# A change to a kernel

A Trainium2 kernel in raw Bass. Each change is traced through the code before it is run; then its result is given, and at the end why.

## The inputs

From the reference program:

~~~python
D_MODEL = 1024
BATCH = 1
SEQ = 1024
DEPTH = 1
DEC_BATCH = 8
DEC_SEQ = 8
PAST_LEN = 2048
PAGE_SIZE = 128
N_HEADS = 8
N_KV_HEADS = 2
REP = N_HEADS // N_KV_HEADS
HEAD_DIM = 64
ATTN_WIDTH = N_HEADS * HEAD_DIM
KV_WIDTH = N_KV_HEADS * HEAD_DIM
WINDOW = 128
ATTN_BLOCK = WINDOW
ROT_DIM = HEAD_DIM // 4
ROPE_THETA = 500000.0
NEG_INF = -1e30
SSM_WIDTH = D_MODEL - ATTN_WIDTH
SSM_GROUP = 16
N_SSM_GROUPS = SSM_WIDTH // SSM_GROUP
SSM_STATE = 64
IN_WIDTH = ATTN_WIDTH + 2 * KV_WIDTH + SSM_WIDTH
PEER_HEADS = 8
N_KEYS = 128
N_EXPERTS = N_KEYS * N_KEYS
PEER_TOPK = 16
PEER_QDIM = 256
PEER_HALF = PEER_QDIM // 2
PEER_CHUNK = 128
RMS_EPS = 1e-5
kernel_name = 'hymba_swa_s5_peer_step'
~~~

The reference program's inputs, by name, type and shape:

~~~text
x_prompt: float32 [1, 1024, 1024]
x_sample: float32 [8, 8, 1024]
cache_k: float32 [1, 8, 128, 2, 64]
cache_v: float32 [1, 8, 128, 2, 64]
state_ssm_re: float32 [1, 8, 32, 64]
state_ssm_im: float32 [1, 8, 32, 64]
norm_mix: float32 [1, 1024]
w_in: float32 [1, 1024, 1280]
b_in: float32 [1, 1280]
attn_sinks: float32 [1, 8]
ssm_lam_re: float32 [1, 32, 64]
ssm_lam_im: float32 [1, 32, 64]
ssm_log_step: float32 [1, 32]
ssm_b_re: float32 [1, 32, 64, 16]
ssm_b_im: float32 [1, 32, 64, 16]
ssm_c_re: float32 [1, 32, 16, 64]
ssm_c_im: float32 [1, 32, 16, 64]
ssm_d: float32 [1, 512]
ssm_w_glu: float32 [1, 512, 512]
ssm_b_glu: float32 [1, 512]
norm_attn_out: float32 [1, 512]
norm_ssm_out: float32 [1, 512]
w_out: float32 [1, 1024, 1024]
norm_ffn: float32 [1, 1024]
peer_w_query: float32 [1, 1024, 2048]
peer_sub_keys: float32 [1, 8, 2, 128, 128]
peer_u: float32 [1, 16384, 1024]
peer_v: float32 [1, 16384, 1024]
norm_final: float32 [1024]
~~~

## The kernel

This version passes the check below. Parts that the changes do not touch are left out, as marked.

~~~python
from contextlib import ExitStack
import concourse.bass as bass
import numpy as np
from concourse import mybir
F32 = mybir.dt.float32
U32 = mybir.dt.uint32
ALU = mybir.AluOpType
ACT = mybir.ActivationFunctionType
AX = mybir.AxisListType
P = 128
D = 1024
KD = D // P
SEQ, NB, DEC = 1024, 8, 8
NS_ROWS = NB * DEC
PT = SEQ // P
ROWS_PAD = (PT + 1) * P
assert 2 * NS_ROWS == P
PAST = 2048
HEADS, KV, REP, HD = 8, 2, 4, 64
AW = HEADS * HD
W = 128
ROT = HD // 4
HALF = ROT // 2
SW = D - AW
GRP, CH, ST = 32, 16, 64
assert PT % 2 == 0
PAIRS = GRP // 2
L = 8
CK = SEQ // L
NC = CK + NB
IN_W = AW + 2 * KV * HD + SW
U_COL = AW + 2 * KV * HD
EH, KEYS, TOPK, QH = 8, 128, 16, 128
EPS = 1e-5
NEG = float(np.float32(-1e30))
SCALE = HD ** -0.5
# ... lines 37 to 41 left out
class Count:
    def __init__(self, sem, step=1):
        self.sem, self.step = sem, step
        self.first = 2 if step == 1 else 1
    def prime(self, eng):
        assert self.step == 1
        eng.sem_inc(self.sem, 1)
    def mark(self, ins):
        ins.then_inc(self.sem, 16 if self.step >= 16 else 1)
    def of(self, eng, t):
        if isinstance(t, int) and t + self.first <= 0:
            return
        eng.wait_ge(self.sem, (t + self.first) * self.step)
    def held(self, eng, t):
        self.of(eng, t)
        eng.nop(nofuse=True)
class Steps:
    def __init__(self, sem):
        self.sem, self.n = sem, 0
    def mark(self, ins):
        self.n += 1
        ins.then_inc(self.sem, 1)
        return self.n
    def chain(self, eng, ins):
        self.mark(ins)
        eng.wait_ge(self.sem, self.n)
class Core:
    def __init__(self, nc, ctx, sems):
        self.nc, self.ctx, self.sems = nc, ctx, sems
    def sb(self, name, shape, dt=F32):
        return self.ctx.enter_context(self.nc.sbuf_tensor(name, shape, dt))
    def ps(self, name, shape):
        return self.ctx.enter_context(self.nc.psum_tensor(name, shape, F32))
    def sem(self, name):
        self.sems.append(self.nc.alloc_semaphore(name=name))
        return self.sems[-1]
    def count(self, name, step=1):
        return Count(self.sem(name), step)
    def steps(self, name):
        return Steps(self.sem(name))
# ... lines 82 to 84 left out
def mix_tokens(nc, sems, a, s, shared):
    with ExitStack() as ctx:
        c = Core(nc, ctx, sems)
        w_in = c.sb("w_in", [P, KD, IN_W])
        w_top, g_attn, ident, half = shared.w_top, shared.g_attn, shared.ident, shared.half
        b_in = c.sb("b_in", [P, IN_W])
        g_mix = c.sb("g_mix", [P, KD])
        sink = c.sb("sink", [P, HEADS])
        xt = c.sb("xt", [P, 2, D])
        xk = c.sb("xk", [P, 2, D])
        rope = c.sb("rope", [P, 2, 2 * HALF])
        mask = c.sb("mask", [P, 2, 2 * W])
        xs = c.sb("xs", [P, D])
        xT = c.sb("xT", [P, KD, P])
        pj = c.sb("pj", [P, 2, IN_W])
        rt = c.sb("rt", [P, 4, HEADS + KV, HALF])
# ... lines 101 to 103 left out
        sc = c.sb("sc", [P, HEADS, 2 * W])
        pr = c.sb("pr", [P, HEADS, 2 * W])
        ptr = c.sb("ptr", [P, 2 * HEADS, P])
        at = c.sb("at", [P, AW])
        at2 = c.sb("at2", [P, AW])
        aT = c.sb("aT", [P, AW // P, P])
        small = c.sb("small_a", [P, 8, HEADS])
        stat = c.sb("stat_a", [P, 8])
        mx, nm, sd, es, rs, den, rden = (small[:, i, :] for i in range(7))
        ssx, msx, rsx, ssa, msa, rsa = (stat[:, i:i + 1] for i in range(6))
        PJ = c.ps("PJ", [P, 3, 512])
        SC = c.ps("SC", [P, 4, 2, 2 * W])
# ... lines 116 to 122 stand in the diff
        tables_in, xk_in = c.count("tables_in", 32), c.count("xk_in", 16)
        u_out = c.count("u_out", 16)
        x1_out = c.count("x1_out", 16)
        names = ("ssx_done rsx_done xs_done x_turned xT_done projected pj_done roped v_kept qk_turned "
                 "qkT_done scored maxed shifted probs_done p_turned ptr_act ptr_dve weighed at_done "
                 "ssa_done rsa_done at2_done a_turned aT_done mixed x1_done msx_done msa_done rope_mul "
# ... lines 129 to 131 left out
        W_COLS = ((0, 512), (512, U_COL), (U_COL, IN_W))
        def x_is_in(eng, t, p):
            eng.wait_ge(x_in[p], (t - p + 2) * 8)
        def steps(eng, step):
            step(0, 0, first=True)
            with eng.Fori(0, PT // 2 - 1) as i:
# ... lines 138 to 140 left out
        with nc.Block() as block:
            @block.sync
            def _(sp):
# ... lines 144 to 146 left out
                def load_tables(t, p):
# ... lines 148 to 150 left out
                    tables_in.mark(sp.dma_start(mask[:, p, :], a["mask"][bass.ts(t, P), :]))
# ... lines 152 to 157 left out
                def store_u(t, p):
                    k["pj_done"].held(sp, t)
                    u_out.held(sp, t - 1)
                    u_out.mark(sp.dma_start(s["u"][bass.ts(t, P), :], pj[:, p, U_COL:]))
# ... lines 162 to 169 left out
                        load_residual(t + 1, 1 - p)
                    store_u(t + 1, 1 - p)
                load_x(0, 0)
                load_x(1, 1)
                sp.dma_start(ident[:], a["ident"]).then_inc(weights, 16)
                sp.dma_start(g_mix[:], a["g_mix"]).then_inc(weights, 16)
# ... lines 176 to 189 stand in the diff
                sp.dma_start(a["new_v_prompt"], pj[:, 1, AW + KV * HD:U_COL]).then_inc(kept, 16)
                sp.dma_start(s["pj"], pj[0:NS_ROWS, 0, 0:U_COL]).then_inc(kept, 16)
                store_x1(PT - 1, 1)
                sp.wait_ge(kept, 16 * 3)
                x1_out.held(sp, PT - 1)
                u_out.held(sp, PT)
            @block.gpsimd
            def _(pool):
                for n in ("roped", "rsx_done", "msx_done", "v_kept", "rsa_done", "msa_done", "rope_mul"):
                    k[n].prime(pool)
                def rstd(t, src, ms, out, width, ready, mid, done):
                    ready.held(pool, t)
                    mid.mark(pool.tensor_scalar(ms, src, 1.0 / width, EPS, ALU.mult, ALU.add))
                    mid.held(pool, t)
                    done.mark(pool.tensor_tensor(out, ms, half[:], ALU.pow))
                def rstd_x(t):
                    k["xs_done"].held(pool, t - 1)
                    rstd(t, ssx, msx, rsx, D, k["ssx_done"], k["msx_done"], k["rsx_done"])
                def rstd_a(t):
                    rstd(t, ssa, msa, rsa, AW, k["ssa_done"], k["msa_done"], k["rsa_done"])
                def rotate(t, p):
                    heads = pj[:, p, 0:AW + KV * HD].rearrange("p (h d) -> p h d", d=HD)
                    x1, x2 = heads[:, :, 0:HALF], heads[:, :, HALF:ROT]
                    cos = bcast(rope[:, p, 0:HALF], HEADS + KV, 1)
                    sin = bcast(rope[:, p, HALF:], HEADS + KV, 1)
# ... lines 215 to 224 left out
                def step(t, p, first=False, last=False):
# ... lines 226 to 228 left out
                    k["v_kept"].mark(pool.tensor_copy(vb[:, p, :], pj[:, p, AW + KV * HD:U_COL]))
# ... lines 230 to 234 left out
                pool.wait_ge(weights, 16 * N_W)
# ... lines 236 to 274 left out
            def _(dve):
# ... lines 276 to 291 left out
                def take_projection(t, p):
# ... lines 293 to 295 left out
                    for b, (lo, hi) in enumerate(W_COLS):
                        ins = nc.vector.tensor_tensor(pj[:, p, lo:hi], PJ[:, b, 0:hi - lo], b_in[:, lo:hi], ALU.add)
                    k["pj_done"].mark(ins)
                def divide(t):
# ... lines 300 to 302 left out
                    k["at_done"].mark(nc.vector.tensor_tensor(
                        at[:].rearrange("p (h d) -> p h d", d=HD), X[:].rearrange("p (h d) -> p h d", d=HD),
                        bcast(rden, HD, 2), ALU.mult))
                    k["at_done"].of(dve, t)
                    k["a_turned"].of(dve, t - 1)
                    k["ssa_done"].mark(nc.vector.tensor_tensor_reduce(at2[:], at[:], at[:], 1.0, 0.0,
                                                                      ALU.mult, ALU.add, ssa))
                def normalise_out(t):
                    k["ssa_done"].of(dve, t)
                    k["rsa_done"].of(dve, t)
                    k["at2_done"].mark(nc.vector.tensor_scalar(at2[:], at[:], rsa, None, ALU.mult))
# ... lines 314 to 325 left out
                def step(t, p, first=False, last=False):
# ... lines 327 to 337 left out
                    for h in range(HEADS):
                        ins = nc.vector.tensor_tensor_reduce(
                            sc[:, h, :], SC[:, h // 2, h % 2, :], mask[:, p, :], SCALE, sink[:, h:h + 1],
# ... lines 341 to 344 left out
                    k["shifted"].mark(nc.vector.tensor_tensor(sd, sink[:], mx, ALU.subtract))
# ... lines 346 to 358 left out
                dve.wait_ge(weights, 16 * N_W)
# ... lines 360 to 362 left out
                dve.wait_ge(late, 16 * 3)
# ... lines 364 to 369 left out
            def _(pe):
# ... lines 371 to 375 left out
                    for j in range(KD):
                        ins = nc.tensor.transpose(PJ[:, j // 4, (j % 4) * P:(j % 4 + 1) * P],
                                                  xs[:, j * P:(j + 1) * P], ident[:])
                    k["x_turned"].mark(ins)
                def project(t):
                    k["xT_done"].of(pe, t)
# ... lines 382 to 388 stand in the diff
                            ins = nc.tensor.matmul(PJ[:, b, 0:hi - lo], xT[:, j, :], w_in[:, j, lo:hi],
                                                   start=(j == 0), stop=(j == KD - 1))
                    k["projected"].mark(ins)
                def turn_out(t):
                    k["at2_done"].of(pe, t)
                    for j in range(AW // P):
                        ins = nc.tensor.transpose(X[:, j * P:(j + 1) * P], at2[:, j * P:(j + 1) * P], ident[:])
                    k["a_turned"].mark(ins)
                def mix(t):
                    k["aT_done"].of(pe, t)
                    for b in range(2):
                        for j in range(AW // P):
                            ins = nc.tensor.matmul(PJ[:, b, :], aT[:, j, :], w_top[:, j, 512 * b:512 * b + 512],
                                                   start=(j == 0), stop=(j == AW // P - 1))
                    k["mixed"].mark(ins)
                def step(t, p, first=False, last=False):
# ... lines 405 to 407 left out
                    for r in range(REP):
                        nc.tensor.transpose(QK[:, r * P:(r + 1) * P], pj[:, p, r * P:(r + 1) * P], ident[:])
                    k["qk_turned"].mark(nc.tensor.transpose(
                        QK[:, 512:512 + P], pj[:, p, AW:AW + KV * HD], ident[:]))
# ... lines 412 to 415 left out
                    for h in range(HEADS):
                        g, r = divmod(h, REP)
                        ins = nc.tensor.matmul(SC[:, h // 2, h % 2, :], qT[g * HD:(g + 1) * HD, r, :],
                                               kT[g * HD:(g + 1) * HD, :, :].rearrange("p a n -> p (a n)"),
# ... lines 420 to 427 left out
                    for h in range(HEADS):
                        for w in range(2):
                            n = 2 * h + w
                            ins = nc.tensor.transpose(SCf[:, n * P:(n + 1) * P], pr[:, h, w * W:(w + 1) * W], ident[:])
# ... lines 432 to 436 left out
                    for h in range(HEADS):
                        g = h // REP
                        for w in range(2):
                            ins = nc.tensor.matmul(X[:, h * HD:(h + 1) * HD], ptr[:, 2 * h + w, :],
                                                   vb[:, w, g * HD:(g + 1) * HD], start=(w == 0), stop=(w == 1))
                    k["weighed"].mark(ins)
                pe.wait_ge(weights, 16 * N_W)
                turn_x(0)
                project(0)
                pe.wait_ge(late, 16 * 3)
# ... lines 447 to 450 left out
class Once:
    def __init__(self, core, phase):
        self.core, self.phase, self.sems = core, phase, {}
    def __getitem__(self, name):
        if name not in self.sems:
            self.sems[name] = self.core.sem(f"{self.phase}_{name}")
        return self.sems[name]
def mix_samples(nc, sems, a, s, shared):
    with ExitStack() as ctx:
        c = Core(nc, ctx, sems)
# ... lines 461 to 472 stand in the diff
        pr = c.sb("pr_s", [P, 4, NK])
        ptb = c.sb("ptb", [P, 4, P])
        ptn = c.sb("ptn", [DEC, 4, P])
        small = c.sb("small_s", [P, 8, 4])
        stat = c.sb("stat_s", [P, 4])
        oS = c.sb("o_s", [P, 4, HD])
        at = c.sb("at_s", [R, AW])
        at2 = c.sb("at2_s", [R, AW])
        aT = c.sb("aT_s", [P, AW // P, R])
        mx, nm, sd, es, rs, den, rden = (small[:, i, :] for i in range(7))
        ss, ms, rstd = (stat[0:R, i:i + 1] for i in range(3))
        TR = c.ps("TR", [P, 512])
        KB = c.ps("KB", [P, NB, P])
        SS = c.ps("SS", [P, KV, 512])
# ... lines 487 to 514 stand in the diff
                sp.wait_ge(stores, 16 * 6)
            @block.gpsimd
            def _(pool):
                pool.wait_ge(ev["ss"], 1)
                pool.tensor_scalar(ms, ss, 1.0 / AW, EPS, ALU.mult, ALU.add).then_inc(ev["ms"], 1)
                pool.wait_ge(ev["ms"], 1)
                pool.tensor_tensor(rstd, ms, half[0:R, :], ALU.pow).then_inc(ev["rstd"], 1)
            @block.scalar
            def _(act):
                act.wait_ge(ev["q_turned"], 1)
                nc.scalar.activation(qT[:], TR[:, 0:REP * R].rearrange("p (r b i) -> p b r i", r=REP, i=DEC), ACT.Copy)
                nc.scalar.activation(kT[:, :, W:NK], TR[:, REP * R:5 * R].rearrange("p (b i) -> p b i", i=DEC),
                                     ACT.Copy).then_inc(ev["qT"], 1)
                act.wait_ge(ev["shifted"], 1)
                for n in range(4):
                    nc.scalar.activation(pr[:, n, :], sc[:, n, :], ACT.Exp, bias=nm[:, n:n + 1], accum_out=rs[:, n:n + 1])
                nc.scalar.activation(es, sd, ACT.Exp).then_inc(ev["probs"], 1)
                act.wait_ge(ev["p_turned"], 1)
                nc.scalar.activation(ptb[:].rearrange("p n m -> p (n m)"), KB[:, 0:4, :].rearrange("p n m -> p (n m)"),
# ... lines 534 to 544 stand in the diff
                        n = 2 * g + hf
                        ins = nc.vector.tensor_tensor_reduce(
                            sc[:, n, :], SS[:, g, hf * NK:(hf + 1) * NK], mask[:], SCALE, sink[:, g:g + 1],
                            ALU.add, ALU.max, mx[:, n:n + 1])
                ins.then_inc(ev["maxed"], 1)
                dve.wait_ge(ev["maxed"], 1)
                nc.vector.tensor_scalar(nm, mx, -1.0, None, ALU.mult)
                nc.vector.tensor_tensor(sd.rearrange("p (g f) -> p g f", g=KV), bcast(sink[:], 2, 2),
                                        mx.rearrange("p (g f) -> p g f", g=KV), ALU.subtract).then_inc(ev["shifted"], 1)
# ... lines 554 to 559 left out
                nc.vector.tensor_tensor(oS[:], PO[:, 0, 0:4 * HD].rearrange("p (n d) -> p n d", d=HD),
                                        bcast(rden, HD, 2), ALU.mult).then_inc(ev["o_done"], 1)
                dve.wait_ge(back_in, 16 * NB * KV)
                nc.vector.tensor_tensor_reduce(at2[:], at[:], at[:], 1.0, 0.0, ALU.mult, ALU.add, ss).then_inc(ev["ss"], 1)
                dve.wait_ge(ev["ss"], 1)
                dve.wait_ge(ev["rstd"], 1)
                nc.vector.tensor_scalar(at2[:], at[:], rstd, None, ALU.mult).then_inc(ev["at2"], 1)
                dve.wait_ge(ev["a_turned"], 1)
                nc.vector.tensor_tensor(aT[:], TR[:, 0:4 * R].rearrange("p (k n) -> p k n", n=R), bcast(g_attn[:], R, 2),
                                        ALU.mult).then_inc(ev["aT"], 1)
                dve.wait_ge(ev["mixed"], 1)
                for b in range(2):
                    row = xr[:, 512 * b:512 * b + 512]
                    ins = nc.vector.tensor_tensor(row, PO[0:R, b, :], row, ALU.add)
                ins.then_inc(ev["x1"], 1)
            @block.tensor
            def _(pe):
                pe.wait_ge(qkv_in, 16)
# ... lines 578 to 584 stand in the diff
                pe.wait_ge(ev["qT"], 1)
                pe.wait_ge(ev["kT"], 1)
                for g in range(KV):
                    for b in range(NB):
                        row = 32 * (b % 4)
                        ins = nc.tensor.matmul(SS[row:row + 32, g, (b // 4) * NK:(b // 4 + 1) * NK],
                                               qT[g * HD:(g + 1) * HD, b].rearrange("p r i -> p (r i)"),
                                               kT[g * HD:(g + 1) * HD, b, :], start=True, stop=True)
                ins.then_inc(ev["scored"], 1)
                pe.wait_ge(ev["probs"], 1)
                for n in range(4):
                    nc.tensor.transpose(KB[:, n, :], pr[:, n, 0:W], ident[:])
                for n in range(4):
                    ins = nc.tensor.transpose(KB[0:DEC, 4 + n, :], pr[:, n, W:NK], ident[:])
                ins.then_inc(ev["p_turned"], 1)
                pe.wait_ge(ev["ptb"], 1)
                pe.wait_ge(ev["ptn"], 1)
                for b in range(NB):
                    for g in range(KV):
                        n, row = 2 * g + b // 4, 32 * (b % 4)
                        out = PO[row:row + 32, 0, n * HD:(n + 1) * HD]
                        nc.tensor.matmul(out, ptb[:, n, row:row + 32], vc[:, b, g * HD:(g + 1) * HD], start=True, stop=False)
                        ins = nc.tensor.matmul(out, ptn[:, n, row:row + 32], vn[:, b, g * HD:(g + 1) * HD],
                                               start=False, stop=True)
                ins.then_inc(ev["weighed"], 1)
                pe.wait_ge(ev["at2"], 1)
                for j in range(AW // P):
                    ins = nc.tensor.transpose(TR[:, j * R:(j + 1) * R], at2[:, j * P:(j + 1) * P], ident[0:R, 0:R])
                ins.then_inc(ev["a_turned"], 1)
                pe.wait_ge(ev["aT"], 1)
                for b in range(2):
                    for j in range(AW // P):
                        ins = nc.tensor.matmul(PO[0:R, b, :], aT[:, j, :], w_top[:, j, 512 * b:512 * b + 512],
                                               start=(j == 0), stop=(j == AW // P - 1))
# ... lines 619 to 624 stand in the diff
        self.half = c.sb("minus_half", [P, 1])
def run_ssm(nc, sems, a, s):
    with ExitStack() as ctx:
        c = Core(nc, ctx, sems)
        ident = c.sb("ident_c", [P, P])
        U2 = c.sb("U2", [P, L * SW])
        U2g = c.sb("U2g", [P, GRP * L * CH])
        Us = c.sb("Us", [NB, GRP, L, CH])
# ... lines 633 to 650 left out
        h0 = [c.sb(f"h0_{x}", [P, PAIRS, NB]) for x in "ri"]
        HS = [c.sb(f"HS_{x}", [P, PAIRS, NB]) for x in "ri"]
# ... lines 653 to 658 left out
        ev = Once(c, "m")
        dv, ac, pl = c.steps("dve_steps"), c.steps("act_steps"), c.steps("pool_steps")
        loads, u_in, us_in, toe, stores = (c.sem(n) for n in ("loads_m", "u_in", "us_in", "toe_in", "stores_m"))
        copied = c.sem("bu_copied")
        y_copied = c.sem("y_copied")
        def tell(eng, name):
            eng.sem_inc(ev[name], 1)
        def mul(eng, st, dst, x, y, t1, t2, part, neg=False):
            if part == 0:
                eng.tensor_tensor(t1, x[0], y[0], ALU.mult)
                st.chain(eng, eng.tensor_tensor(t2, x[1], y[1], ALU.mult))
                st.chain(eng, eng.tensor_tensor(dst, t1, t2, ALU.subtract))
                return
            eng.tensor_tensor(t1, x[0], y[1], ALU.mult)
            st.chain(eng, eng.tensor_tensor(t2, x[1], y[0], ALU.mult))
            if neg:
                st.chain(eng, eng.scalar_tensor_tensor(dst, t1, -1.0, t2, ALU.mult, ALU.subtract))
            else:
                st.chain(eng, eng.tensor_tensor(dst, t1, t2, ALU.add))
        def reduce_angle(eng, st, r, k, x, quarter):
            st.chain(eng, eng.tensor_scalar(k, x, 1.0 / TWO_PI, 0.25 if quarter else 0.0, ALU.mult, ALU.add))
            st.chain(eng, eng.tensor_scalar(k, k, ROUND, None, ALU.add))
            st.chain(eng, eng.tensor_scalar(k, k, ROUND, None, ALU.subtract))
            st.chain(eng, eng.scalar_tensor_tensor(r, k, -PI_HI, x, ALU.mult, ALU.add))
            st.chain(eng, eng.scalar_tensor_tensor(r, k, -PI_LO, r, ALU.mult, ALU.add))
            if quarter:
                st.chain(eng, eng.tensor_scalar(r, r, float(np.float32(np.pi / 2)), None, ALU.add))
            st.chain(eng, eng.tensor_scalar(r, r, PI_MAX, -PI_MAX, ALU.min, ALU.max))
        with nc.Block() as block:
            @block.sync
            def _(sp):
                sp.dma_start(lstep[:], a["log_step"]).then_inc(loads, 16)
                for x, part in enumerate(("re", "im")):
                    sp.dma_start(lam[x][:], a[f"lam_{part}"]).then_inc(loads, 16)
                    sp.dma_start(Bm[x][:], a[f"b_{part}"]).then_inc(loads, 16)
                    sp.dma_start(Cm[x][:], a[f"c_{part}"]).then_inc(loads, 16)
                    sp.dma_start(h0[x][:], a[f"h0_{part}"]).then_inc(loads, 16)
                sp.dma_start(dsk[:].rearrange("p g c -> p (g c)"), a["d_skip"].to_broadcast([CH, SW])).then_inc(loads, 16)
                sp.dma_start(ident[:], a["ident"]).then_inc(loads, 16)
                sp.dma_start(U2[:], s["u"][0:SEQ, :].rearrange("(c j) n -> c (j n)", j=L)).then_inc(u_in, 16)
                for j in range(L):
                    src = s["u"][SEQ:SEQ + NS_ROWS, :].rearrange("(b j) (g n) -> j b g n", j=L, n=CH)
                    sp.dma_start(Us[:, :, j, :], src[j]).then_inc(us_in, 16)
# ... lines 702 to 706 left out
                for lo in (SEQ, SEQ + NS_ROWS):
                    sp.dma_start(s["y_ssm"][lo:lo + NS_ROWS, :].rearrange("(b j) n -> b (j n)", j=L),
                                 Us[:].rearrange("b g j n -> b (g j n)")).then_inc(stores, 16)
                sp.wait_ge(ev["h_prompt"], 1)
                sp.dma_start(a["ssm_re_prompt"], v["g1"][:]).then_inc(stores, 16)
                sp.dma_start(a["ssm_im_prompt"], v["g2"][:]).then_inc(stores, 16)
                sp.wait_ge(ev["h_sample"], 1)
                sp.dma_start(a["ssm_re_sample"], HS[0][:]).then_inc(stores, 16)
                sp.dma_start(a["ssm_im_sample"], HS[1][:]).then_inc(stores, 16)
                sp.wait_ge(y_copied, 16)
                sp.dma_start(s["y_ssm"][0:SEQ, :].rearrange("(c j) n -> c (j n)", j=L), U2[:]).then_inc(stores, 16)
                sp.wait_ge(stores, 16 * 7)
# ... lines 719 to 736 left out
            def _(act):
                def f(dst, src, func, **kw):
                    ac.chain(act, nc.scalar.activation(dst, src, func, **kw))
                act.wait_ge(loads, 16 * 11)
# ... lines 741 to 758 left out
                nc.scalar.activation(XT[:, :, CK:NC], PA[:, 0, 0:GRP * NB].rearrange("p (g n) -> p g n", n=NB),
# ... lines 760 to 777 left out
                for b in range(8):
# ... lines 779 to 781 left out
                    nc.scalar.activation(out, PA[0:NB, b, :].rearrange("p (q j n) -> p q j n", q=4, j=L),
# ... lines 783 to 789 left out
            def _(dve):
# ... lines 791 to 793 left out
                dve.wait_ge(loads, 16 * 11)
# ... lines 795 to 884 left out
                x = [bcast(PW[i][:, L, :], NB, 2) for i in range(2)]
                y = [h0[i][:] for i in range(2)]
                t1, t2 = (t[:, 0:PAIRS * NB].rearrange("p (q n) -> p q n", n=NB) for t in (T1, T2))
# ... lines 888 to 892 left out
            def _(pe):
                pe.wait_ge(loads, 16 * 11)
# ... lines 895 to 901 left out
                for g in range(GRP):
                    ins = nc.tensor.transpose(PA[:, 0, g * NB:(g + 1) * NB], Us[:, g].rearrange("b j n -> b (j n)"),
                                              ident[0:NB, 0:NB])
# ... lines 905 to 936 left out
                def outputs(b, lo, hi, xlo, part):
# ... lines 938 to 952 left out
class PerTile:
    def __init__(self, sem, per):
        self.sem, self.n, self.base, self.per = sem, 0, 0, per
    def chain(self, eng, t, ins, nop=False):
        self.n += 1
        ins.then_inc(self.sem, 1)
        eng.wait_ge(self.sem, self.n if t is None else self.base + t * self.per + self.n)
# ... lines 960 to 966 left out
def retrieve_experts(nc, sems, a, s):
    with ExitStack() as ctx:
        c = Core(nc, ctx, sems)
        KS, NSLOT, UR, VR, DG = TOPK, EH * TOPK, 8, 4, 4
# ... lines 971 to 988 left out
        xr = c.sb("xr", [P, D])
# ... lines 990 to 994 left out
        S = c.sb("S", [P, EH, KEYS])
# ... lines 996 to 1008 left out
        idx_f = c.sb("idx_f", [P, EH, KS])
        idx_next = c.sb("idx_next", [P, NSLOT], U32)
        idx = c.sb("idx", [P, NSLOT], U32)
        idx_first = c.sb("idx_first", [P, KS], U32)
# ... lines 1013 to 1029 left out
        weights = c.sem("weights_e")
        early, bottom = c.sem("weights_e1"), c.sem("weights_e2")
        y_in, xr_in = c.count("y_in", 16), c.count("xr_in", 16)
        stored = c.sem("stored_e")
# ... lines 1034 to 1038 left out
        u_in = [c.sem(f"u_in{i}") for i in range(UR)]
        v_in = [c.sem(f"v_in{i}") for i in range(VR)]
        dots = c.sem("dots_done")
        pv = c.sem("v_used")
        gelus, wgts, diags = c.sem("gelus"), c.sem("weights_done"), c.sem("diags_done")
        dch = PerTile(c.sem("dve_steps_e"), DVE_STEPS)
        def ring_in(eng, sems, t, s_):
            n = len(sems)
            eng.wait_ge(sems[s_ % n], t * (16 * NSLOT // n) + 16 * (s_ // n + 1))
# ... lines 1048 to 1052 left out
        with nc.Block() as block:
            @block.sync
            def _(sp):
# ... lines 1056 to 1058 left out
                def load_xr(t):
                    k["acc_begun"].held(sp, t - 1)
                    xr_in.mark(sp.dma_start(xr[:], s["x1"][bass.ts(t, P), :]))
                def out(t, n):
                    k["out_ready"].held(sp, t)
                    dst = a["y"][bass.ts(t, P), :] if n == P else a["y"][SEQ:SEQ + n, :]
# ... lines 1065 to 1067 left out
                    sp.sem_inc(k["out_stored"].sem, 1)
# ... lines 1069 to 1075 left out
                sp.dma_start(w_bot[:], a["w_out"][AW:D, :].rearrange("(k p) n -> p k n", p=P)).then_inc(bottom, 16)
                sp.dma_start(g_ffn[:], a["g_ffn"].to_broadcast([P, D])).then_inc(bottom, 16)
                sp.dma_start(fold[:], a["fold"]).then_inc(weights, 16)
                sp.dma_start(g_fin[:], a["g_final"].to_broadcast([P, D])).then_inc(weights, 16)
                sp.dma_start(place[:], a["place"].to_broadcast([P, NCAND])).then_inc(weights, 16)
                sp.dma_start(keys[:].rearrange("d c n -> d (c n)"), a["keys"]).then_inc(weights, 16)
                sp.dma_start(wq[:], a["w_query"].rearrange("(k p) n -> p k n", p=P)).then_inc(weights, 16)
# ... lines 1083 to 1089 left out
                out(PT, NS_ROWS)
            @block.gpsimd
            def _(pool):
# ... lines 1093 to 1097 left out
                def gather_u(t, h, j):
# ... lines 1099 to 1101 left out
                    gather(u_ring, "u_table", *((idx_first, j) if h == 0 else (idx, s_)), u_in, s_)
# ... lines 1103 to 1107 left out
                def retrieve(turn, t):
                    k["idx_taken"].held(pool, t)
                    for h, u, _ in blocks(turn, t):
                        if h == EH:
                            k["last_taken"].held(pool, t)
                            k["first_taken"].held(pool, t + 1)
# ... lines 1114 to 1117 left out
                k["first_taken"].held(pool, 0)
# ... lines 1119 to 1125 left out
            def _(act):
# ... lines 1127 to 1129 left out
                def prepare(t, h, j):
                    at = (h, j)
                    if at == (0, 3):
                        y_in.of(act, t)
                        k["y_gelu"].mark(A(y[:], y[:], ACT.Gelu))
                    elif at == (0, 6):
                        k["y_turned"].of(act, t)
                        k["yT_done"].mark(A(flat(yT[:]), TQ[:, 0, :], ACT.Copy))
                    elif at == (0, 14):
                        k["zb_done"].of(act, t)
                        k["gate_y"].mark(A(z[:], z[:], ACT.Sigmoid))
                    elif at == (1, 6):
                        k["ms_y_done"].of(act, t)
                        k["sd_y_done"].mark(A(sd_y, ms_y, ACT.Sqrt))
                    elif at == (2, 9):
                        k["ms_x_done"].of(act, t)
                        k["sd_x_done"].mark(A(sd_x, ms_x, ACT.Sqrt))
                    elif at == (3, 2):
# ... lines 1148 to 1150 left out
                    elif at in ((3, 8), (3, 12), (4, 4), (4, 8)):
                        n = "abcd"[((3, 8), (3, 12), (4, 4), (4, 8)).index(at)]
# ... lines 1153 to 1155 left out
                    elif at in ((3, 15), (5, 0)):
                        n = "ab"[at == (5, 0)]
# ... lines 1158 to 1162 left out
                    elif at == (6, 12):
# ... lines 1164 to 1171 left out
                def take_gates(t, halves):
# ... lines 1173 to 1175 left out
                    for lo, hi, up in ((0, NS_ROWS, NSLOT // 2), (NS_ROWS, P, NSLOT)) if halves else ((0, P, NSLOT),):
                        n = NSLOT // 2 if halves else NSLOT
                        ins = A(gate[lo:hi, 0:n], gate_next[lo:hi, up - n:up], ACT.Copy)
# ... lines 1179 to 1186 left out
                def retrieve(turn, t):
# ... lines 1188 to 1203 left out
                    root_out(t, NS_ROWS if turn == "samples" else P)
# ... lines 1205 to 1221 left out
            def _(dve):
                V = nc.vector
# ... lines 1224 to 1226 left out
                def best16(vals, where, src, tmp):
                    dch_(V.max(vals[:, 0:8], src), True)
                    V.max_index(where[:, 0:8], vals[:, 0:8], src)
                    dch_(V.match_replace(tmp, vals[:, 0:8], src, LOWEST), True)
                    dch_(V.max(vals[:, 8:16], tmp), True)
                    dch_(V.max_index(where[:, 8:16], vals[:, 8:16], tmp), True)
                def pairwise(src, dst, op):
                    n = 0
                    for a0, a1, w in BLOCKS:
                        m = a1 - a0
                        x = bcast(src[:, :, 0, a0:a1], w, 3)
                        yy = bcast(src[:, :, 1, 0:w], m, 2)
                        ins = V.tensor_tensor(dst[:, :, n:n + m * w].rearrange("p h (m w) -> p h m w", w=w), x, yy, op)
                        n += m * w
                    return ins
                def prepare(t, h, j):
                    at = (h, j)
                    if at == (0, 13):
                        k["z_done"].of(dve, t)
                        k["zb_done"].mark(V.tensor_tensor(z[:], ZS[:, 0, :], b_glu[:], ALU.add))
                    elif at == (1, 3):
                        k["gate_y"].of(dve, t)
                        dch_(V.tensor_tensor(y[:], y[:], z[:], ALU.mult))
                        dch_(V.tensor_tensor_reduce(z[:], y[:], y[:], 1.0, 0.0, ALU.mult, ALU.add, ss_y))
                        k["ms_y_done"].mark(V.tensor_scalar(ms_y, ss_y, 1.0 / SW, EPS, ALU.mult, ALU.add))
                    elif at == (1, 9):
                        k["sd_y_done"].of(dve, t)
                        dch_(V.reciprocal(rs_y, sd_y))
                        k["yn_done"].mark(V.tensor_scalar(y[:], y[:], rs_y, None, ALU.mult))
                    elif at == (1, 13):
                        k["yn_turned"].of(dve, t)
                        k["ynT_done"].mark(V.tensor_tensor(yT[:], TQ[:, 0, :].rearrange("p (k n) -> p k n", n=P),
                                                           bcast(g_ssm[:], P, 2), ALU.mult))
                    elif at == (2, 6):
# ... lines 1261 to 1263 left out
                        V.tensor_tensor(xr[:, 0:512], OP[:, 0, :], xr[:, 0:512], ALU.add)
                        dch_(V.tensor_tensor(xr[:, 512:D], OP[:, 1, :], xr[:, 512:D], ALU.add))
                        k["xr_done"].mark(V.tensor_tensor_reduce(xn_next[:], xr[:], xr[:], 1.0, 0.0, ALU.mult, ALU.add, ss_x))
                        k["xr_done"].of(dve, t)
                        k["ms_x_done"].mark(V.tensor_scalar(ms_x, ss_x, 1.0 / D, EPS, ALU.mult, ALU.add))
                    elif at == (2, 12):
                        k["sd_x_done"].of(dve, t)
                        dch_(V.reciprocal(rs_x, sd_x))
                        k["xn_done"].mark(V.scalar_tensor_tensor(xn_next[:], xr[:], rs_x, g_ffn[:], ALU.mult, ALU.mult))
                    elif h in (4, 5) and j % 2 == 1:
# ... lines 1274 to 1278 left out
                        if i == 7:
                            dve.sem_inc(k[f"topped_{n}"].sem, 1)
                    elif at == (6, 1):
                        dch_(V.tensor_copy(top_f[:], top_i[:]))
                        dch_(V.tensor_scalar(top_f[:, :, 0, :], top_f[:, :, 0, :], float(KEYS), None, ALU.mult))
# ... lines 1284 to 1288 left out
                    elif at == (6, 10):
                        V.tensor_copy(pos_f[:], pos[:])
                        k["nmax_done"].mark(V.tensor_scalar(nmax[:], best[:, :, 0:1].rearrange("p h o -> p (h o)"), -1.0, None, ALU.mult))
                        k["nmax_done"].of(dve, t)
                    elif at == (6, 14) or (h == 7 and j <= 12 and j % 2 == 0):
                        e = 0 if h == 6 else 1 + j // 2
                        dch_(V.tensor_tensor(match, bcast(place[:], KS, 1), bcast(pos_f[:, e, :], NCAND, 2), ALU.is_equal))
                        dch_(V.tensor_tensor(match, match, bcast(cid[:, e, :], KS, 1), ALU.mult))
                        dch_(V.tensor_reduce(idx_f[:, e, :], match, AX.X, ALU.add))
                    elif at == (7, 13):
                        k["idx_taken"].of(dve, t - 1)
                        k["gate_taken"].of(dve, t - 1)
                        k["idx_ready"].mark(V.tensor_copy(idx_next[:], idx_f[:].rearrange("p h k -> p (h k)")))
                        k["idx_ready"].of(dve, t)
                        k["ex_done"].of(dve, t)
                        dch_(V.reciprocal(esum[:], esum[:]))
                        k["gate_ready"].mark(V.tensor_tensor(gate_next[:].rearrange("p (h k) -> p h k", k=KS), ex[:],
                                                             bcast(esum[:], KS, 2), ALU.mult))
                def take(t, mark, dst, h0, n, halves, src=idx_next):
                    for lo, hi, up in ((0, NS_ROWS, 0), (NS_ROWS, P, EH // 2)) if halves else ((0, P, 0),):
                        cols = slice(KS * (h0 + up), KS * (h0 + up + n))
                        ins = V.tensor_copy(dst[lo:hi, 0:KS * n], src[lo:hi, cols])
                    mark.mark(ins)
                def take_first(t, halves):
                    k["idx_ready"].of(dve, t)
                    take(t, k["first_taken"], idx_first, 0, 1, halves)
                def take_rest(t, halves):
                    take(t, k["idx_taken"], idx, 0, EH // 2 if halves else EH, halves)
                def take_last(t):
                    k["idx_taken"].of(dve, t)
                    take(t, k["last_taken"], idx_last, EH - 1, 1, False, src=idx)
                def product(t, h, j):
# ... lines 1321 to 1325 left out
                    V.tensor_tensor_reduce(row, row, xn[:], 1.0, 0.0, ALU.mult, ALU.add, dot[:, s_:s_ + 1]).then_inc(dots, 1)
                def weigh(t, h):
                    cols = slice(KS * h, KS * (h + 1))
                    dve.wait_ge(gelus, t * EH + h + 1)
                    V.tensor_tensor(wgt[:, cols], act_w[:, cols], gate[:, cols], ALU.mult).then_inc(wgts, 1)
                def sum_out(t, n, used):
                    k["out_stored"].of(dve, t - 1)
                    dve.wait_ge(pv, used + VR)
                    k["acc_taken"].mark(V.tensor_copy(xo[0:n, :], acc[0:n, :]))
                    k["acc_taken"].of(dve, t)
                    k["ss_o_done"].mark(V.tensor_tensor_reduce(squares[0:n, :], xo[0:n, :], xo[0:n, :], 1.0, 0.0,
                                                               ALU.mult, ALU.add, ss_o[0:n]))
                    k["ss_o_done"].of(dve, t)
                    k["ms_o_done"].mark(V.tensor_scalar(ms_o[0:n], ss_o[0:n], 1.0 / D, EPS, ALU.mult, ALU.add))
                def norm_out(t, n):
                    k["sd_o_done"].of(dve, t)
                    dch_(V.reciprocal(rs_o[0:n], sd_o[0:n]))
                    k["out_ready"].mark(V.scalar_tensor_tensor(xo[0:n, :], xo[0:n, :], rs_o[0:n], g_fin[0:n, :],
                                                               ALU.mult, ALU.mult))
                def retrieve(turn, t):
                    turn_now[0] = t
                    for h, u, prep in blocks(turn, t):
                        for j in range(KS):
# ... lines 1349 to 1356 left out
                            if (h, j) == (EH - 1, KS - 1) and turn != "samples":
                                take_first(t + 1, turn == "eighth")
# ... lines 1359 to 1361 left out
                    n, slots = (NS_ROWS, NSLOT // 2) if turn == "samples" else (P, NSLOT)
                    sum_out(t, n, t * NSLOT + slots)
                    norm_out(t, n)
                for n in ("zb_done yn_done ynT_done xr_done xn_done topped_a topped_b first_taken last_taken idx_taken idx_ready nmax_done gate_ready "
                          "acc_taken ss_o_done ms_y_done ms_x_done ms_o_done out_ready").split():
                    k[n].prime(dve)
                dve.sem_inc(dots, UR)
                dve.wait_ge(early, 64)
                for h in range(EH):
                    for j in range(KS):
                        if (h, j) == (2, 0):
                            dve.wait_ge(bottom, 16 * 2)
# ... lines 1374 to 1380 stand in the diff
                    prepare(1, 0, j)
                dch.loop_begins()
                with dve.Fori(0, PT - 1) as t:
                    retrieve("steady", t)
                dch.turn_ends()
                retrieve("eighth", PT - 1)
                dch.turn_ends()
                retrieve("samples", PT)
            @block.tensor
            def _(pe):
                def prepare(t, h, j):
                    at = (h, j)
                    if at == (0, 4):
# ... lines 1394 to 1398 left out
                    elif at == (0, 9):
# ... lines 1400 to 1404 left out
                    elif at == (1, 11):
# ... lines 1406 to 1409 left out
                    elif at in ((2, 1), (2, 3)):
                        b = int(at == (2, 3))
# ... lines 1412 to 1418 left out
                    elif at == (2, 15):
# ... lines 1420 to 1437 left out
                    elif at in ((3, 13), (4, 10)):
# ... lines 1439 to 1446 left out
                def begin(t):
                    k["xr_done"].of(pe, t)
                    k["acc_taken"].of(pe, t - 1)
                    for b in range(2):
                        ins = nc.tensor.matmul(ACC[:, b, :], ident[:], xr[:, 512 * b:512 * b + 512],
# ... lines 1452 to 1473 left out
                for h in range(EH):
                    for j in range(KS):
                        if (h, j) == (2, 0):
                            pe.wait_ge(bottom, 16 * 2)
                        elif (h, j) == (3, 0):
                            pe.wait_ge(weights, 16 * 5)
# ... lines 1480 to 1486 left out
def hybrid_layer(nc, a, s):
# ... lines 1488 to 1492 left out
    with ExitStack() as ctx:
        shared = Shared(Core(nc, ctx, sems))
        mix_tokens(nc, sems, a, s, shared)
        mix_samples(nc, sems, a, s, shared)
# ... lines 1497 to 1500 left out
def host_layout(x):
    f = {n: np.ascontiguousarray(np.asarray(v)) for n, v in x.items()}
    rows = np.zeros((ROWS_PAD, D), np.float32)
    rows[:SEQ] = f["x_prompt"].reshape(SEQ, D)
    rows[SEQ:SEQ + NS_ROWS] = f["x_sample"].reshape(NS_ROWS, D)
    pos = np.zeros(ROWS_PAD, np.float32)
    pos[:SEQ] = np.arange(SEQ)
    pos[SEQ:SEQ + NS_ROWS] = np.tile(PAST + np.arange(DEC), NB)
# ... lines 1509 to 1511 left out
    q, key = np.arange(P)[:, None], np.arange(W)[None, :]
    off = np.float32(NEG / SCALE)
    mask = np.zeros((ROWS_PAD, 2 * W), np.float32)
    for t in range(PT):
        own = np.where(key <= q, 0, off)
        before = np.where((key > q) & (t > 0), 0, off)
        mask[t * P:(t + 1) * P] = np.concatenate([own, before] if t % 2 == 0 else [before, own], axis=1)
    i, key = (np.arange(P) % DEC)[:, None], np.arange(W + DEC)[None, :]
    mask_s = np.where((key > i) & (key <= W + i), 0, off).astype(np.float32)
# ... lines 1521 to 1523 left out
    cols = np.concatenate([np.arange(AW).reshape(KV, REP, HD).transpose(1, 0, 2).ravel(), np.arange(AW, IN_W)])
    out = {
        "x": rows, "rope": rope, "mask": mask, "mask_s": mask_s,
        "ident": np.eye(P, dtype=np.float32), "fold": np.tile(np.eye(P // 2, P, dtype=np.float32), (2, 1)),
        "minus_half": np.full((P, 1), -0.5, np.float32),
        "w_in": f["w_in"][0][:, cols], "b_in": f["b_in"].reshape(1, IN_W)[:, cols],
        "g_mix": np.ascontiguousarray(f["norm_mix"].reshape(KD, P).T),
        "g_attn": np.ascontiguousarray(f["norm_attn_out"].reshape(AW // P, P).T),
        "g_ssm": np.ascontiguousarray(f["norm_ssm_out"].reshape(SW // P, P).T),
        "g_ffn": f["norm_ffn"].reshape(1, D), "g_final": f["norm_final"].reshape(1, D),
        "sink": f["attn_sinks"].reshape(1, HEADS),
        "sink_s": np.ascontiguousarray(np.broadcast_to(
            f["attn_sinks"].reshape(KV, 1, REP, 1), (KV, 4, REP, DEC)).reshape(KV, P).T),
        "w_out": f["w_out"][0], "w_glu": f["ssm_w_glu"][0], "b_glu": f["ssm_b_glu"].reshape(1, SW),
        "cache_k": f["cache_k"].reshape(NB, W, KV * HD), "cache_v": f["cache_v"].reshape(NB, W, KV * HD),
# ... lines 1539 to 1550 left out
OUTPUTS = {
    "y": (SEQ + NS_ROWS, D), "new_k_prompt": (W, KV * HD), "new_v_prompt": (W, KV * HD),
    "ssm_re_prompt": (P, PAIRS), "ssm_im_prompt": (P, PAIRS),
    "new_k_sample": (NB, W, KV * HD), "new_v_sample": (NB, W, KV * HD),
    "ssm_re_sample": (P, PAIRS, NB), "ssm_im_sample": (P, PAIRS, NB),
}
SCRATCH = {
    "u": (ROWS_PAD, SW), "x1": (ROWS_PAD, D), "pj": (NS_ROWS, U_COL),
    "attn_s": (P, 4 * HD), "y_ssm": (ROWS_PAD, SW),
}
def kernel(**inputs):
# ... lines 1562 to 1578 left out
    window = (1, 1, W, KV, HD)
    windows = (1, NB, W, KV, HD)
    return (got["y"][:SEQ].reshape(1, SEQ, D), got["y"][SEQ:].reshape(NB, DEC, D),
# ... lines 1582 to 1585 left out
~~~

## The check

Each version is built for the chip and then run in the instruction-level simulator with its race detector on. The run must end, and the outputs must be finite and agree with the reference within bounds. A version can fail by a data race, a semaphore race, a deadlock, NaN or inf, wrong values, a read of memory that it has not written, or a refusal by the build. The simulator fills memory that was never written with NaN and refuses most reads of bytes that still belong to an earlier tile.

## Change 1, to the kernel above

~~~diff
--- before.py
+++ after.py
@@ -116,7 +116,8 @@
         X = c.ps("X", [P, 512])
         QK = SC[:, 2:4, :, :].rearrange("p b c n -> p (b c n)")
         SCf = SC[:, :, :, :].rearrange("p b c n -> p (b c n)")
-        weights, w_in_in, late = c.sem("weights_in"), c.sem("w_in_in"), c.sem("late_in")
+        weights, late = c.sem("weights_in"), c.sem("late_in")
+        w_in_in = [c.sem(f"w_in_in{b}") for b in range(3)]
         kept = c.sem("kv_out")
         zeroed = c.sem("zeroed_a")
         x_in = [c.sem("x_in_even"), c.sem("x_in_odd")]
@@ -176,14 +177,20 @@
                 sp.dma_start(half[:], a["minus_half"]).then_inc(weights, 16)
                 sp.dma_start(b_in[:], a["b_in"].to_broadcast([P, IN_W])).then_inc(weights, 16)
                 w_rows = a["w_in"].rearrange("(k p) n -> p k n", p=P)
-                for lo, hi in W_COLS:
-                    sp.dma_start(w_in[:, :, lo:hi], w_rows[:, :, lo:hi]).then_inc(w_in_in, 16)
+                for b in (2, 0, 1):
+                    lo, hi = W_COLS[b]
+                    sp.dma_start(w_in[:, :, lo:hi], w_rows[:, :, lo:hi]).then_inc(w_in_in[b], 16)
                 load_tables(0, 0)
                 sp.dma_start(sink[:], a["sink"].to_broadcast([P, HEADS])).then_inc(late, 16)
                 sp.dma_start(g_attn[:], a["g_attn"]).then_inc(late, 16)
                 sp.dma_start(w_top[:], a["w_out"][0:AW, :].rearrange("(k p) n -> p k n", p=P)).then_inc(late, 16)
                 load_residual(0, 0)
                 store_u(0, 0)
+                sp.dma_start(shared.kc[:], a["cache_k"].rearrange("b j n -> j b n")).then_inc(shared.caches_in, 16)
+                sp.dma_start(shared.vc[:], a["cache_v"].rearrange("b j n -> j b n")).then_inc(shared.caches_in, 16)
+                sp.dma_start(shared.mask_s[:], a["mask_s"]).then_inc(shared.caches_in, 16)
+                sp.dma_start(shared.sink_s[:], a["sink_s"]).then_inc(shared.caches_in, 16)
+                sp.dma_start(shared.x_s[:], a["x"][SEQ:SEQ + NS_ROWS, :]).then_inc(shared.caches_in, 16)
                 steps(sp, step)
                 k["roped"].held(sp, PT)
                 sp.dma_start(a["new_k_prompt"], pj[:, 1, AW:AW + KV * HD]).then_inc(kept, 16)
@@ -382,7 +389,7 @@
                     for b in (2, 0, 1):
                         lo, hi = W_COLS[b]
                         if isinstance(t, int) and t == 0:
-                            pe.wait_ge(w_in_in, 16 * 3)
+                            pe.wait_ge(w_in_in[b], 16)
                         if b == 0:
                             k["x1_done"].of(pe, t - 2)
                         for j in range(KD):
@@ -461,12 +468,8 @@
         w_top, g_attn, ident, half = shared.w_top, shared.g_attn, shared.ident, shared.half
         R, NK = NS_ROWS, W + DEC
         qkv = c.sb("qkv_s", [R, U_COL])
-        xr = c.sb("xr_s", [R, D])
-        kc = c.sb("kc", [P, NB, P])
-        vc = c.sb("vc", [P, NB, P])
+        kc, vc, mask, sink, xr = shared.kc, shared.vc, shared.mask_s, shared.sink_s, shared.x_s
         vn = c.sb("vn", [DEC, NB, P])
-        mask = c.sb("mask_s", [P, NK])
-        sink = c.sb("sink_s", [P, KV])
         qT = c.sb("qT_s", [P, NB, REP, DEC])
         kT = c.sb("kT_s", [P, NB, NK])
         sc = c.sb("sc_s", [P, 4, NK])
@@ -487,28 +490,25 @@
         PO = c.ps("PO", [P, 2, 512])
         ev = Once(c, "s")
         loads, qkv_in, back_in, stores = c.sem("loads_s"), c.sem("qkv_in"), c.sem("back_in"), c.sem("stores_s")
+        def back(eng, hf):
+            eng.wait_ge(ev["o_out"], 16)
+            for b in range(4 * hf, 4 * hf + 4):
+                for g in range(KV):
+                    src = s["attn_s"][32 * (b % 4):32 * (b % 4) + 32, (2 * g + hf) * HD:(2 * g + hf + 1) * HD]
+                    eng.dma_start(at[b * DEC:(b + 1) * DEC, g * 256:(g + 1) * 256].rearrange("i (r d) -> i r d", d=HD),
+                                  src.rearrange("(r i) d -> i r d", i=DEC)).then_inc(back_in, 16)
         with nc.Block() as block:
             @block.sync
             def _(sp):
                 sp.dma_start(qkv[:], s["pj"]).then_inc(qkv_in, 16)
-                sp.dma_start(kc[:], a["cache_k"].rearrange("b j n -> j b n")).then_inc(loads, 16)
-                sp.dma_start(vc[:], a["cache_v"].rearrange("b j n -> j b n")).then_inc(loads, 16)
                 sp.dma_start(vn[:], s["pj"][:, AW + KV * HD:U_COL].rearrange("(b i) n -> i b n", i=DEC)).then_inc(loads, 16)
-                sp.dma_start(mask[:], a["mask_s"]).then_inc(loads, 16)
-                sp.dma_start(sink[:], a["sink_s"]).then_inc(loads, 16)
-                sp.dma_start(xr[:], a["x"][SEQ:SEQ + R, :]).then_inc(loads, 16)
                 for n, lo in (("k", AW), ("v", AW + KV * HD)):
                     out = a[f"new_{n}_sample"]
                     sp.dma_start(out[:, 0:W - DEC, :], a[f"cache_{n}"][:, DEC:W, :]).then_inc(stores, 16)
                     sp.dma_start(out[:, W - DEC:W, :], s["pj"][:, lo:lo + KV * HD].rearrange("(b i) n -> b i n", i=DEC)).then_inc(stores, 16)
                 sp.wait_ge(ev["o_done"], 1)
                 sp.dma_start(s["attn_s"], oS[:].rearrange("p n d -> p (n d)")).then_inc(ev["o_out"], 16)
-                sp.wait_ge(ev["o_out"], 16)
-                for b in range(NB):
-                    for g in range(KV):
-                        src = s["attn_s"][32 * (b % 4):32 * (b % 4) + 32, (2 * g + b // 4) * HD:(2 * g + b // 4 + 1) * HD]
-                        sp.dma_start(at[b * DEC:(b + 1) * DEC, g * 256:(g + 1) * 256].rearrange("i (r d) -> i r d", d=HD),
-                                     src.rearrange("(r i) d -> i r d", i=DEC)).then_inc(back_in, 16)
+                back(sp, 0)
                 sp.wait_ge(ev["x1"], 1)
                 for lo in (SEQ, SEQ + R):
                     sp.dma_start(s["x1"][lo:lo + R, :], xr[:]).then_inc(stores, 16)
@@ -534,11 +534,12 @@
                                      ACT.Copy).then_inc(ev["ptb"], 1)
                 nc.scalar.activation(ptn[:].rearrange("p n m -> p (n m)"),
                                      KB[0:DEC, 4:8, :].rearrange("p n m -> p (n m)"), ACT.Copy).then_inc(ev["ptn"], 1)
+                back(act, 1)
             @block.vector
             def _(dve):
                 dve.wait_ge(ev["k_turned"], 1)
                 nc.vector.tensor_copy(kT[:, :, 0:W], KB[:]).then_inc(ev["kT"], 1)
-                dve.wait_ge(loads, 16 * 6)
+                dve.wait_ge(shared.caches_in, 16 * 5)
                 dve.wait_ge(ev["scored"], 1)
                 for g in range(KV):
                     for hf in range(2):
@@ -578,7 +579,7 @@
                 for r in range(5):
                     ins = nc.tensor.transpose(TR[:, r * R:(r + 1) * R], qkv[:, r * P:(r + 1) * P], ident[0:R, 0:R])
                 ins.then_inc(ev["q_turned"], 1)
-                pe.wait_ge(loads, 16 * 6)
+                pe.wait_ge(shared.caches_in, 16 * 5)
                 for b in range(NB):
                     ins = nc.tensor.transpose(KB[:, b, :], kc[:, b, :], ident[:])
                 ins.then_inc(ev["k_turned"], 1)
@@ -619,6 +620,12 @@
                 ins.then_inc(ev["mixed"], 1)
 class Shared:
     def __init__(self, c):
+        self.kc = c.sb("kc", [P, NB, P])
+        self.vc = c.sb("vc", [P, NB, P])
+        self.mask_s = c.sb("mask_s", [P, W + DEC])
+        self.sink_s = c.sb("sink_s", [P, KV])
+        self.x_s = c.sb("x_s", [NS_ROWS, D])
+        self.caches_in = c.sem("caches_in")
         self.w_top = c.sb("w_top", [P, AW // P, D])
         self.g_attn = c.sb("g_attn", [P, AW // P])
         self.ident = c.sb("ident", [P, P])
@@ -1374,7 +1381,8 @@
                         elif (h, j) == (3, 0):
                             dve.wait_ge(weights, 16 * 5)
                         prepare(0, h, j)
-                take_first(0, False)
+                        if (h, j) == (6, 14):
+                            k["first_taken"].mark(V.tensor_copy(idx_first[:], idx_f[:, 0, :]))
                 take_rest(0, False)
                 for j in range(KS):
                     product(0, 0, j)
~~~

### Trace

1. The hunks in order.
 - Semaphores in `mix_tokens`: the single `w_in_in` becomes a list of three.
 - SP of `mix_tokens`: `w_in` loads in the order 2, 0, 1, one semaphore each. After `store_u(0, 0)` come five new DMAs into `shared.kc`, `vc`, `mask_s`, `sink_s`, `x_s`, on `caches_in`.
 - PE `project`: waits `w_in_in[b]` at 16.
 - `mix_samples` allocations: five buffers become names from `shared`; `vn` stays local.
 - SP of `mix_samples`: five loads leave `loads`, only `vn` remains on it; `back` is split into two halves.
 - ACT: `back(act, 1)` is added.
 - DVE and PE: `wait_ge(loads, 16 * 6)` becomes `wait_ge(shared.caches_in, 16 * 5)`.
 - `Shared`: five buffers and a semaphore are added.
 - Prologue of `retrieve_experts`: `take_first(0, False)` is replaced by a copy from `idx_f[:, 0, :]` after (6, 14).

2. Split weights. SP issues b=2 (columns 768 to 1280), b=0 (0 to 512), b=1 (512 to 768), each with +16 on its own semaphore. PE at t=0 visits b = 2, 0, 1 and waits 16 on `w_in_in[b]` before `w_in[:, j, lo:hi]`. Could a bank be read from a slice not yet landed? Each slice has one DMA and one semaphore whose full count is 16, and the matmul columns are exactly that slice. Later tiles read the same slices on the same PE queue, behind those waits. Closed.

3. Early cache loads. Sources are `cache_k`, `cache_v`, `mask_s`, `sink_s` and rows 1024 to 1088 of `x`, all inputs, so no producer is needed. Destinations belong to `Shared`, made before `mix_tokens`, so their bytes are not the token phase's buffers. Five DMAs give 80 on `caches_in`, and both waiters ask for 80, so no partial count can satisfy either. The growth per partition is 4096 + 4096 + 544 + 8 + 4096 = 12840 bytes. The large printed token buffers are `w_in` 40 KiB, `w_top` 16 KiB, `pj` 10 KiB and several of 8 KiB or less; some lines are left out, so a total cannot be formed, but the printed ones stay well below the 208 KiB usable.

4. Who reads the moved names? PE transposes `kc` after `pe.wait_ge(shared.caches_in, 16 * 5)`, and reads `vc` later on the same queue. DVE reads `mask`, `sink` and `xr` after its own wait at 80. SP stores `xr` after `ev["x1"]`, which DVE raises after its addition. All five buffers are covered.

5. The old wait at 96 on `loads` covered six DMAs: `kc`, `vc`, `vn`, `mask`, `sink`, `xr`. The sixth, `vn`, is still written by
 `sp.dma_start(vn[:], s["pj"][...]...).then_inc(loads, 16)`.
 Who now waits on `loads`? Both former waits, on PE and DVE, were replaced by the `caches_in` wait. The SP stream waits on `o_done`, `o_out`, `x1` and `stores`. GpSimd waits on `ss` and `ms`. ACT waits on `q_turned`, `shifted`, `p_turned` and then `o_out`. No printed line waits on `loads`.

6. The reader of `vn` is PE:
 `nc.tensor.matmul(out, ptn[:, n, row:row + 32], vn[:, b, g * HD:(g + 1) * HD], ...)`.
 First trip b=0, g=0: n=0, row=0, reads `vn[:, 0, 0:64]`. Middle trip b=4, g=1: n=3, row=0, `vn[:, 4, 64:128]`. Last trip b=7, g=1: n=3, row=96, `vn[:, 7, 64:128]`. The waits in front on PE are `qkv_in` 16, `caches_in` 80, `qT`, `kT`, `probs`, `ptb`, `ptn`.

7. Could one of those waits imply the `vn` DMA by a chain? `qkv_in` belongs to a different DMA, issued before `vn` on SP; its completion says nothing of a later one. `caches_in` DMAs were issued in the token phase. `qT`, `kT`, `probs`, `ptb` and `ptn` stem from `qkv`, `kc`, the mask and earlier PE work; none reads `vn` and none follows a wait by SP on the `vn` load. The next SP wait, on `o_done`, comes after the matmuls, not before them. The PE text of this phase is printed in full from its first wait to `mixed`. The left-out DVE lines between `shifted` and `o_done` come too late for most of it: `probs` is fed by ACT from `shifted`, already raised, and PE then waits only for ACT's `ptb` and `ptn`, unless `ptn` is held by DVE, which the printed ACT lines show it is not.

8. Does the DMA queue give the order? The Trainium skill's DMA page says completion is not FIFO per issuing engine, and that data is known to have landed only once the DMA's own semaphore has its full count. So the write to `vn` and PE's sixteen reads of it have no ordering edge. On most timings the small load lands first, which makes values likely right, but the accesses stay unordered.

9. Split `back`. SP takes hf=0 (b 0 to 3), ACT hf=1 (b 4 to 7), eight DMAs each, disjoint rows of `at`: 0 to 31 and 32 to 63. Both wait `o_out` at 16, raised by the one store. DVE waits `back_in` at 256 = 16 × 16, the total. ACT issuing DMA is HWDGE and plain, so legal. ACT's earlier work ends before `o_out` is needed, so no cycle arises.

10. Prologue copy. At (6, 14), e=0: the reduction fills `idx_f[:, 0, :]` under `dch_`, which chains before the copy. `idx_first` takes fp32 to uint32, as `idx_next` does. `first_taken` is still marked once in the prologue. `take_rest` loses the `idx_ready` wait inside `take_first`; does it read `idx_next` early? At (7, 13) DVE itself executes `k["idx_ready"].of(dve, t)` right after the mark, and `take_rest` follows on that queue. Closed.

11. Weighing: steps 2, 3, 4, 9 and 10 close. Step 5 leaves the `vn` load without any waiter, on every schedule, and the race detector compares ordering rather than luck of timing. A read of unwritten bytes would require PE's read to come before the load, so it ranks second. The forecast is a race between SP's DMA into `vn` and PE's `vn` matmuls.

Verdict before the run: it fails with a data race (chance of passing: 4 in 100).

### Result

The version failed with a data race.

~~~text
RaceCondition: Single-core race (core 0)
READ(vn) without proper synchronization with prior op WRITE(vn) that updates loads_s to 16, but this READ only waited on loads_s >= 0. The prior op is SDMA packets on HWDGE queue of SP (qSPDynamicHW) engines 0,1,2,3,4,5,6,7 (#71 on engine 0).
Prior Instruction I-1354 :  SP DMACopy out=[dt.float32@vn_set:[[1024, 8], [128, 8], [1, 128]]] in=[dt.float32@scratch_pj_set+640:[[768, 8], [6144, 8], [1, 128]]] queue=qSPDynamicHW mode=Copy oob_is_err=True cce_op=AluOpType.bypass single_packet=False ant_dge_precooked=True  update:S[loads_s]+=16
Current Instruction I-1480 :  PE Matmult out=[dt.float32@PO_set:[[1024, 32], [1, 64]]] in=[dt.float32@vn_set:[[1024, 8], [1, 64]], dt.float32@ptn_set:[[512, 8], [1, 32]]] start_tensor_calc=False stop_tensor_calc=True tile_size=(32, 32) tile_position=(0, 0) 
~~~

## Trying a fix

Steps 5 to 8 found it: I-1354 is the `vn` load raising `loads_s` to 16, and I-1480 is step 6's first trip, having waited for 0. PE needs a wait for 16, `vn` being the only load left there, before the `vn` matmuls.

~~~diff
--- before.py
+++ after.py
@@ -601,4 +601,5 @@
                 pe.wait_ge(ev["ptb"], 1)
                 pe.wait_ge(ev["ptn"], 1)
+                pe.wait_ge(loads, 16)
                 for b in range(NB):
                     for g in range(KV):
~~~

All sixteen reads of `vn` now follow the full count of its one DMA on the same PE queue. SP issues that load without waiting for PE, so no cycle arises. The run stopped in the sample phase, so the split `back` there and the prologue copy into `idx_first` behind it are still untested. Their printed waits hold, though left-out lines around the prologue copy leave some risk of a second fault. Chance of passing: 88 in 100.

The patched version passed the check.

The run confirms that a wait for `loads` at 16 on PE closes the race; the patched version was not run on a chip. It cures the fault and keeps every hunk of change 1. The split `back` and the prologue copy passed with the rest, but no run tested either alone. At the first trip the `vc` matmul, which reads no `vn`, is held too; a wait beside the `caches_in` one would also serve.

## Why change 1 failed

The rule is in the Trainium skill's DMA page: data is known to have landed only at the full completion count. Before the change, PE's `wait_ge(loads, 16 * 6)`, six DMAs at 16 each, protected the read. Without a wait a chip has no ordering here either and could multiply stale `vn`; a load that lands early would hide it.

The trace in hindsight. The forecast was right. Steps 5 to 7 decided it, and step 8 added the completion rule.

Step 7 gives an incomplete list: `qT`, `kT`, `probs`, `ptb` and `ptn` "stem from `qkv`, `kc`, the mask and earlier PE work". `sink` also feeds `probs`, through `mx` and `sd`; it is a `caches_in` load, so the conclusion stands. The same step's remark on left-out DVE lines was closed by the printed ACT and PE lines.

Step 3 formed no space total, because some lines are left out; the patched version keeps the same buffers and passed, so the build accepted the growth. Step 10's `dch_` chaining rests partly on a helper whose definition is not printed.

To carry over. When some of the loads that share one counted semaphore are moved to another and the waits are renamed with them, list every DMA that still increments the old semaphore and find, for each buffer left behind, a wait on the full count that every read follows, on the reader's own queue or through a chain of waits.
